# A change to a kernel

A Trainium2 kernel in Tile. Each change is traced through the code before it is run; then its result is given, and at the end why.

## The inputs

From the reference program:

~~~python
D_MODEL = 1024
BATCH = 1
SEQ = 256
DEPTH = 1
N_META = 16
D_MIX = 2 * D_MODEL
SSD_HEAD_DIM = 64
SSD_HEADS = 24
D_SSD = SSD_HEADS * SSD_HEAD_DIM
SSD_GROUPS = 4
SSD_STATE = 128
SSD_CONV = 4
SSD_CHUNK = 128
D_XBC = D_SSD + 2 * SSD_GROUPS * SSD_STATE
D_SC = D_MIX - D_SSD
SC_CONV = 3
D_IN = D_SSD + D_XBC + SSD_HEADS + 3 * D_SC
PEER_HEADS = 8
PEER_KEYS = 128
PEER_EXPERTS = PEER_KEYS * PEER_KEYS
PEER_TOPK = 16
PEER_QDIM = 256
PEER_HALF = PEER_QDIM // 2
PEER_BLOCK = 512
EPS = 1e-6
DEPTH_2 = 2
N_A_LAYERS = DEPTH_2 // 2
N_B_LAYERS = DEPTH_2 - N_A_LAYERS
HG_EXPAND = 128
HG_HEADS = D_MODEL // HG_EXPAND
HG_DV = D_MODEL // HG_HEADS
HG_CHUNK = 32
ATT_HEAD_DIM = 64
ATT_Q_HEADS = D_MODEL // ATT_HEAD_DIM
ATT_KV_HEADS = 2
ATT_GROUP = ATT_Q_HEADS // ATT_KV_HEADS
WINDOW = 128
D_FF = 2816
CONV_WIDTH = 3
F32 = jnp.float32
_drawn_inputs = setup_inputs
def setup_inputs(seed=0):
    out = dict(first_inputs(seed))
    for name, value in second_inputs(seed + 1).items():
        if name != "x":
            out[name + "_2"] = value
    return out
def setup_inputs(seed=0):
    import zlib
    import numpy as np
    out = dict(_drawn_inputs(seed))
    spreads = {}
    factors = {'hg_norm_2': 3.036,
     'hg_lb_logits_2': 7.027,
     'hg_out_norm_2': 5.064,
     'kv_norm_2': 8.0,
     'attn_norm_2': 8.0,
     'attn_sinks_2': 83.793,
     'ffn_norm_2': 2.838,
     'ffn_conv_b_2': 4.368,
     'final_norm_2': 22.842}
    for name, (base, spread) in spreads.items():
        noise = np.random.default_rng([zlib.crc32(name.encode()), seed]).standard_normal(out[name].shape)
        drawn = base * np.exp(spread * noise) if base else spread * noise
        out[name] = __import__('jax').numpy.asarray(drawn.astype(out[name].dtype))
    for name, factor in factors.items():
        out[name] = (out[name] * factor).astype(out[name].dtype)
    return out
~~~

## The kernel

This version passes the check below. Parts that the changes do not touch are left out, as marked.

~~~python
import numpy as np
from contextlib import ExitStack
import concourse.bass as bass
import concourse.tile as tile
from concourse import mybir
import concourse._compat as _compat
def _quiet(msg, *args, **kwargs):
    pass
_compat.warn_once_per_call_stack = _quiet
_compat.log.warn_once_per_call_stack = _quiet
try:
    bass.log.warn_once_per_call_stack = _quiet
except Exception:
    pass
F = mybir.dt.float32
FR = mybir.dt.float32r
# ... lines 17 to 19 left out
OP = mybir.AluOpType
# ... lines 21 to 25 left out
_C = {}
def _consts():
    cols, off = [], 0
    def put(name, arr):
# ... lines 30 to 32 left out
        cols.append(arr)
# ... lines 34 to 39 left out
    put("tri", i[:, None] <= i[None, :])
    put("ugt", i[:, None] > i[None, :])
    second = off
    lev = [np.eye(128)]
    for l in range(7):
        s = 1 << l
        same = (i[:, None] // (2 * s)) == (i[None, :] // (2 * s))
        lev.append(same & ((i[:, None] // s) % 2 == 0) & ((i[None, :] // s) % 2 == 1))
# ... lines 48 to 59 left out
_po = 0
for _n, _w in (("ssd_norm", 12), ("hg_out_norm", 1),
               ("conv_w", 80), ("conv_b", 20), ("sc_w", 12), ("fw0", 66), ("fw1", 66),
               ("fb0", 22), ("fb1", 22), ("lb", 16)):
    _P[_n] = (_po, _w)
    _po += _w
# ... lines 66 to 71 stand in the diff
        return [(0, 0), (0, 1), (1, 0), (0, 2), (0, 3)]
    return [(0, i) for i in range(nq)] + [(1, i) for i in range(nq - 3)]
def layout(inp):
    g = {k: np.asarray(v) for k, v in inp.items()}
    def A(w, c0):
        w = w[:, c0:c0 + 128]
# ... lines 78 to 86 left out
    for what in MIX:
        if what == "d":
            ch.append(A(wdt, 0))
        elif what == "Z":
            ch += zc[zi:zi + 4]
            zi += 4
        elif what == "S":
# ... lines 94 to 113 left out
    for base in (2048, 3072):
        for n in range(2):
            for q in range(4):
                ch.append(Bc(w, base + n * 512, q))
# ... lines 118 to 120 left out
    for l in range(2):
        w = g["ffn_w_up_2"][l]
        ch = []
        for i in range(NFF):
            ch.append(A(w, i * 128))
            ch.append(A(w, 2816 + i * 128))
# ... lines 127 to 165 left out
GAINS = ("g_mix", "g_ffn", "g_final", "hg_norm", "ffn_norm0", "kv_norm", "attn_norm", "ffn_norm1",
         "final_norm")
def build(tc, a, out):
    nc = tc.nc
    top = ExitStack()
    with top:
        const = top.enter_context(tc.tile_pool(name="const", bufs=1))
        wsp = top.enter_context(tc.tile_pool(name="wsp", bufs=3))
# ... lines 174 to 178 left out
        areap = top.enter_context(tc.tile_pool(name="areap", bufs=1, reuse_waits="tile"))
# ... lines 180 to 194 left out
        class Pool:
            def __init__(self, lo, hi, bufs=1):
                self.off, self.hi, self.bufs, self.tags = int(lo * 1024), int(hi * 1024), bufs, {}
            def tile(self, shape, dtype, name=None, tag=None, bufs=None):
                bufs = bufs or self.bufs
                t = self.tags.get(tag or name)
                if t is None:
                    n = 4
                    for d in shape[1:]:
                        n *= d
                    n = (n + 31) // 32 * 32
                    t = self.tags[tag or name] = [[], 0, shape, dtype]
                    for _ in range(bufs):
                        t[0].append(place(self.off, shape, dtype, name))
                        self.off += n
                    assert self.off <= self.hi, (name, self.off, self.hi)
                slots, i, sh, dt_ = t
                assert sh[1:] == shape[1:] and dt_ == dtype, name
                t[1] = i + 1
                x = slots[i % len(slots)]
                return x[:shape[0]] if shape[0] < 128 else x
        V, S, PE, SP = nc.vector, nc.scalar, nc.tensor, nc.sync
        st = {"n": 0, "dma": 0, "split": 0, "done": 0}
        def link(engine, ins):
            if st.get("chain"):
# ... lines 220 to 224 left out
        def mm(o, l, r, start, stop_):
            st["mm"] = PE.matmul(o, l, r, start=start, stop=stop_)
            link("PE", st["mm"])
        def trp(o, x, idn):
            link("PE", PE.transpose(o, x, idn))
        def bank(tag):
            return ps.tile([128, 512], F, name=tag, tag=tag, bufs=4 if tag == "acc" else 2)
        def tied(ins):
            if st.get("tie"):
                tc.add_manual_dep(ins.ins, st["mm"].ins.name, mybir.DependencyInfo(
                    mybir.DependencyClass.NoSync, mybir.DependencyReason.SCHED_ONLY), reason="order")
            return ins
        def tt(o, x, y, op):
            link("V", tied(V.tensor_tensor(out=o, in0=x, in1=y, op=op)))
        def ts(o, x, s1, s2, op0, op1=None):
            if op1 is None:
# ... lines 241 to 245 left out
        def act(o, i, f, **kw):
            link("S", S.activation(o, i, f, **kw))
        def bcast_rows(ap, off, n):
            return bass.AP(tensor=ap.tensor, offset=ap.offset + off, ap=[[0, 128], [1, n]])
        def load_gain(pool, name):
            t = pool.tile([128, 1024], F, name="gain_" + name, bufs=1)
            SP.dma_start(t, bcast_rows(a["gains"], GAINS.index(name) * 1024, 1024))
            return t
        hr = Pool(56, 64)
        hres = hr.tile([128, 2, 1024], F, name="hres")
        xpp = Pool(0, 32, 2)
# ... lines 257 to 263 left out
        SP.dma_start(hres[:, 0], a["x"][:128])
        nc.gpsimd.memset(grow, 0.0)
        SP.dma_start(grow[:1], a["gains"][:1])
        SP.dma_start(cst[:, :128], a["cst"][:, :128])
# ... lines 268 to 275 left out
        def R(n):
            o_, w_ = _R[n]
            return rows[:, o_:o_ + w_]
        ident, iota = C("ident"), C("iota")
        xTh = const.tile([128, 8, 272], FR, name="xTh")
        xTl = const.tile([128, 8, 272], FR, name="xTl")
# ... lines 282 to 288 stand in the diff
        RAW, SA, HB = 4, 2, 3
# ... lines 290 to 299 stand in the diff
        def split_parts():
# ... lines 301 to 313 stand in the diff
                pump_dma()
            return (lambda: act(h, r, AF.Copy)), low
        def pump():
            while st["split"] < min(len(srcs), st["n"] + SA + 1):
                pump_split()
        def wnext():
            pump()
            return take()
        def take():
            n = st["n"]
            st["n"] += 1
            return hs.pop(n), ls.pop(n)
        posts, sides = [], []
        def post(lag, fn):
            posts.append((st["done"] + lag, fn))
        def run_posts(force=False):
            while True:
                due = [p for p in posts if force or p[0] <= st["done"]]
# ... lines 332 to 336 left out
        def add_side(gen, rate=1.0):
            sides.append([gen, rate, 0.0])
        def step_sides():
            for s in list(sides):
                s[2] += s[1]
                while s[2] > 0.0:
# ... lines 343 to 347 left out
                    s[2] -= 1.0 if c is None else c
        def tick():
            st["done"] += 1
            run_posts()
            step_sides()
        def drain():
            run_posts(True)
            while sides:
                step_sides()
                run_posts(True)
# ... lines 358 to 360 left out
        def mm_a(o, hl, rh, rl, c0, n):
            h, l = (x.rearrange("p (k c) -> p k c", k=8) for x in hl)
# ... lines 363 to 370 left out
        def mm_b(o, hl, xh, xl, k0, sl, first, last, nk=2):
            h, l = (x.rearrange("p (k c) -> p k c", k=nk) for x in hl)
            for j in range(nk):
                mm(o, xh[:, k0 + j, sl], h[:, j], first and j == 0, False)
                mm(o, xh[:, k0 + j, sl], l[:, j], False, False)
                mm(o, xl[:, k0 + j, sl], h[:, j], False, last and j == nk - 1)
        def wb(outs, xh, xl, k0, c0, first, last, gap=None):
            hl = wnext()
            for t in range(2):
                mm_b(outs[t], hl, xh, xl, k0, slice(c0 + t * 128, c0 + t * 128 + 128), first, last)
                if gap is not None:
                    gap()
            tick()
        def rstd_of(ssq, n, width, np_=128, eps=EPS, half=None):
# ... lines 385 to 388 left out
            if half is None:
# ... lines 390 to 393 left out
            for _ in range(3):
                if n <= 2:
                    for c in range(n):
                        c = slice(c, c + 1)
# ... lines 398 to 407 left out
        def tr_half(z, n, h, l, c0, np_=128, later=False):
            p = bank("tr").rearrange("p (k t) -> p k t", k=4)[:, :, :np_]
# ... lines 410 to 412 left out
            act(hh, p, AF.Copy)
            low = lambda: tt(l[:, 4 * n:4 * n + 4, c0:c0 + np_], p, hh.bitcast(F), OP.subtract)
# ... lines 415 to 417 left out
        def mm_ak(o, hl, rh, rl, c0, n, ks):
            h, l = (x.rearrange("p (k c) -> p k c", k=8) for x in hl)
# ... lines 420 to 424 left out
        def start_next(h, l, c0, nh, between):
# ... lines 426 to 433 left out
            st["done"] += nh
            return outs
        def scale_of(s2, r):
            rb = rbp.tile([128, 256], F, name="rb")
            if s2 is not None:
                V.tensor_copy(r, rstd_of(s2, 2, 1024))
            p = bank("sm")
# ... lines 441 to 444 left out
            act(rb, p[:, :256], AF.Copy)
            return rb
        def out_phase(pool, xh, xl, c0, ks, res, sets, nh, rs=None, gap=None):
# ... lines 448 to 450 left out
            def A(b, n, p):
                cc = slice(n * 512, n * 512 + 512)
# ... lines 453 to 495 left out
        def last_phase(pool, xh, xl, ks, res, rs, gain):
            ssb = small.tile([128, 2, 4], F, name="ssb4")
            nq = len(ks)
            def A(b, c0, c1, p, i):
                cc = slice(c0, c1)
# ... lines 501 to 504 left out
            for i, q in enumerate(ks):
# ... lines 506 to 512 left out
            parts = (((512, 1024, bank("acc")),), ((512, 768, bank("acc")), (768, 1024, bank("sm"))))
            def piece(hl, k0, b, part, first, last):
                c0, c1, o = part
                h, l = (x.rearrange("p (k c) -> p k c", k=2)[:, :, c0 - 512:c1 - 512] for x in hl)
                sl, o = slice(b * 128, b * 128 + 128), o[:, :c1 - c0]
                for j in range(2):
                    mm(o, xh[:, k0 + j, sl], h[:, j], first and j == 0, False)
                    mm(o, xh[:, k0 + j, sl], l[:, j], False, False)
                    mm(o, xl[:, k0 + j, sl], h[:, j], False, last and j == 1)
            for i, q in enumerate(ks[:-3]):
                hl = wnext()
                for b in range(2):
                    for part in parts[b]:
                        piece(hl, 2 * q, b, part, i == 0, False)
# ... lines 527 to 531 left out
            for b in range(2):
                for k, part in enumerate(parts[b]):
                    for i, hl in enumerate(hls):
                        piece(hl, 2 * ks[nq - 3 + i], b, part, False, i == 2)
# ... lines 536 to 544 left out
                act(zg[b][:, :512], zg[b][:, :512], AF.Copy, scale=r)
                S.dma_start(out[b * 128:(b + 1) * 128, :512], zg[b][:, :512])
                ts(zg[b][:, 512:], zg[b][:, 512:], r, None, OP.mult)
                SP.dma_start(out[b * 128:(b + 1) * 128, 512:], zg[b][:, 512:])
        pump_dma(1)
        SP.dma_start(hres[:, 1], a["x"][128:])
        pump_dma(2)
        SP.dma_start(metat, a["meta"])
        pump_dma()
        SP.dma_start(cst[:, 128:], a["cst"][:, 128:_CST1])
        SP.dma_start(pv, a["pv"])
        SP.dma_start(rows, bcast_rows(a["rows"], 0, 88))
        m1 = Pool(64, AREA)
        cstm = m1.tile([128, _CST2 - _CST1], F, name="cstm")
        SP.dma_start(cstm, a["cst"][:, _CST1:_CST2])
        tri, ugt = (cstm[:, _C[n][0] - _CST1:_C[n][0] - _CST1 + 128] for n in ("tri", "ugt"))
# ... lines 561 to 564 left out
        st["chain"] = True
        idle = bank("sm")
# ... lines 567 to 577 left out
        def products(i, t, part):
            h, l = (x.rearrange("p (k c) -> p k c", k=2) for x in hls[i])
            for k in range(2):
                sl = slice(T0 + t * 128, T0 + t * 128 + 128)
                mm(ppz[t], (xTl if part == 2 else xTh)[:, 2 * i + k, sl], (l if part == 1 else h)[:, k],
# ... lines 583 to 589 left out
        hls.append(take())
# ... lines 591 to 600 left out
        hls.append(take())
# ... lines 602 to 610 left out
        hls.append(take())
# ... lines 612 to 624 left out
        st["done"] += 3
        squares(xpp, metat, ss3[:16, 1:2], 16)
        st["chain"] = False
# ... lines 628 to 630 left out
            tr_half(norm_half(metat, rm[:16], n, 16), n, xTh, xTl, 0, 16)
        mx_ = Pool(0, 32)
        m2 = Pool(32, 56, 2)
        mixh = mx_.tile([128, 16, 256], FR, name="mixh")
        mixl = mx_.tile([128, 16, 256], FR, name="mixl")
        xbc = m1.tile([128, 20, 272], F, name="xbc")
# ... lines 637 to 642 stand in the diff
        btok = m1.tile([128, 2, 512], F, name="btok")
        cbm = m1.tile([128, 2, 4, 128], F, name="cbm")
        xw = m1.tile([128, 2, 1536], F, name="xw")
        xdt = m1.tile([128, 2, 1536], F, name="xdt")
        yy = m1.tile([128, 2, 1536], F, name="yy")
        hv = lambda t: t.rearrange("p (h d) -> p h d", d=64)
# ... lines 649 to 651 left out
        def dt_side(dtr):
            pdt = bank("sm")
# ... lines 654 to 664 left out
            tt(u, pdt3, R("dt_bias")[:, None, :].to_broadcast([128, 3, 24]), OP.add)
            ts(q, u, -1.0, None, OP.mult)
            tt(q, q, u, OP.max)
            act(e, q, AF.Exp, scale=-1.0)
# ... lines 669 to 676 left out
                tt(q, q, z2, OP.mult)
                ts(q, q, 2.0 / n, None, OP.add)
                if n in (11, 5):
                    yield
            tt(q, q, zz, OP.mult)
            V.memset(dt[:, 0], 0.0)
# ... lines 683 to 688 stand in the diff
                mm(pd[:, c * 24:c * 24 + 24], tri, aa[:, c + 1], True, True)
                mm(pd[:, 48 + c * 24:72 + c * 24], ugt, aa[:, c], True, True)
            mm(pd[:, 96:120], ones, aa[:, 1], True, True)
            yield
            act(ecs.rearrange("p c h -> p (c h)"), pd[:, :48], AF.Exp)
# ... lines 694 to 696 left out
        B0, B1 = slice(T0, T0 + 128), slice(T0 + 128, T0 + 256)
        gtab = dram.tile([128 * 128 * 128, 1], F, name="gtab")
        gtv = gtab.rearrange("(a c) o -> a (c o)", a=128)
        zero = m2.tile([128, 256], F, name="zero", bufs=1)
        V.memset(zero, 0.0)
        def zero_side():
            for i in range(16):
                yield
                SP.dma_start(gtv[:, i * 1024:(i + 1) * 1024].rearrange("a (k c) -> a k c", k=4),
                             zero[:, None, :].to_broadcast([128, 4, 256]))
        def ssd_group(g):
            cc = slice(g * 384, (g + 1) * 384)
            hh = slice(6 * g, 6 * g + 6)
            bc = lambda t, n=128: t[:n, :, None].to_broadcast([n, 6, 64])
            iB, iC, iX = g, 4 + g, 8 + 3 * g
            yield from wait(lambda: flag["dt"] and flag["x"] >= 5 * g + 4)
            pA = bank("tr")
            PE.transpose(pA[:16, :128], xbc[:, iB, :16], ident)
            PE.transpose(pA[:, 128:256], xbc[:, iB, B0], ident)
            pB = bank("tr")
            for j in range(3):
                PE.transpose(pB[:16, j * 128:(j + 1) * 128], xbc[:, iX + j, :16], ident)
            pC = bank("sm")
# ... lines 720 to 722 left out
            act(btok[:16, 0, g * 128:(g + 1) * 128], pA[:16, :128], AF.Copy)
            act(btok[:, 1, g * 128:(g + 1) * 128], pA[:, 128:256], AF.Copy)
            tt(hv(xw[:16, 0, cc]), hv(pB[:16, :384]), bc(dt[:, 0, hh], 16), OP.mult)
            tt(cbm[:, :, g], pC[:, :256].rearrange("p (c t) -> p c t", c=2),
               tri[:, None, :].to_broadcast([128, 2, 128]), OP.mult)
# ... lines 728 to 738 stand in the diff
                for j in range(3):
                    PE.transpose(p[:, j * 128:(j + 1) * 128], xbc[:, iX + j, sl], ident)
            ms0 = segm(0)
            yield
            for c, p in ((0, pD), (1, pE)):
                tt(hv(xdt[:, c, cc]), hv(p[:, :384]), bc(dt[:, c + 1, hh]), OP.mult)
                tt(hv(yy[:, c, cc]), hv(p[:, :384]), bc(R("d_skip")[:, hh]), OP.mult)
            def segs(ms, tag):
# ... lines 747 to 754 stand in the diff
            ms1 = segm(1)
            yield
            pl += segs(ms1, "tr")
            tt(hv(xw[:, 0, cc]), hv(xw[:, 0, cc]), bc(eds[:, 0, hh]), OP.mult)
            tt(hv(xw[:, 1, cc]), hv(xdt[:, 0, cc]), bc(eds[:, 1, hh]), OP.mult)
            yield
            lt = []
            for p in pl:
                x = m2.tile([128, 3, 128], F, name="lt", bufs=4)
                act(x, p[:, :384].rearrange("p (h t) -> p h t", h=3), AF.Exp)
                lt.append(x)
            yield
            for i in range(4):
                tt(lt[i], lt[i], cbm[:, i // 2, g][:, None, :].to_broadcast([128, 3, 128]), OP.mult)
            pS0, pS1 = bank("sm"), bank("sm")
# ... lines 770 to 772 left out
            pr0 = m2.tile([128, 384], F, name="pr0", bufs=1)
            pr1 = m2.tile([128, 384], F, name="pr1", bufs=1)
            act(pr0, pS0[:, :384], AF.Copy)
            tt(hv(pr1), hv(pS0[:, :384]), bc(etot[:, hh]), OP.mult)
            tt(pr1, pr1, pS1[:, :384], OP.add)
            def ydiag(c):
                p = bank("tr")
# ... lines 780 to 786 left out
            po0, po1 = bank("sm"), bank("sm")
# ... lines 788 to 790 left out
            for c, py, po in ((0, py0, po0), (1, py1, po1)):
                yt = m2.tile([128, 384], F, name="yt")
# ... lines 793 to 798 left out
            for c in range(2):
                tt(yy[:, c, cc], yy[:, c, cc], zsil[:, c, cc], OP.mult)
                yt = m2.tile([128, 384], F, name="yt")
# ... lines 802 to 804 left out
            for c in range(2):
                act(yy[:, c, cc], yy[:, c, cc], AF.Copy, scale=r[:, c:c + 1])
            yield
            pF, pG = bank("tr"), bank("tr")
# ... lines 809 to 814 left out
            for j in range(3):
                p = (pF[:, :256], pF[:, 256:], pG[:, :256])[j]
                k = 3 * g + j
                gn = P("ssd_norm")[:, k:k + 1]
                act(mixh[:, k], p, AF.Copy, scale=gn)
                stt(mixl[:, k], p, gn, mixh[:, k].bitcast(F), OP.mult, OP.subtract)
# ... lines 821 to 824 left out
        def xbc_chunk(g, j):
# ... lines 826 to 828 left out
            def fn():
                t = xbc[:, c]
                act(t, pp, AF.Identity, scale=cw[:, c, 3:4], bias=cb[:, c:c + 1])
# ... lines 832 to 853 left out
        def dt_chunk():
# ... lines 855 to 857 left out
            def fn():
                act(dtr, ptd[:24], AF.Copy)
                add_side(dt_side(dtr))
            post(1, fn)
        def sc_chunks(i):
            pc = bank("acc")[:, :258]
            wa(pc, xTh, xTl, T0 - 2, 258)
            cs_ = m2.tile([128, 258], F, name="sccs")
            post(1, lambda pc=pc, cs_=cs_: act(cs_, pc, AF.Copy))
            px = bank("acc")[:, :258]
            wa(px, xTh, xTl, T0 - 2, 258)
            ac = m2.tile([128, 256], F, name="scac")
# ... lines 870 to 877 left out
            def fn(pb=pb, ac=ac, i=i):
                tt(ac, pb, ac, OP.mult)
                act(mixh[:, 12 + i], ac, AF.Copy)
            post(1, fn)
            post(2, lambda ac=ac, i=i: tt(mixl[:, 12 + i], ac, mixh[:, 12 + i].bitcast(F), OP.subtract))
        add_side(zero_side(), 0.5)
        z_chunk()
        si = 0
        for what in MIX[1:]:
            if what == "d":
                dt_chunk()
            elif what == "Z":
                for _ in range(4):
                    z_chunk()
            elif what == "S":
                sc_chunks(si)
                si += 1
            else:
                for j in range(5):
                    xbc_chunk(int(what), j)
                add_side(ssd_group(int(what)))
        drain()
        xq = Pool(64, 80)
        xqh = xq.tile([128, 8, 256], FR, name="xqh")
        xql = xq.tile([128, 8, 256], FR, name="xql")
        nzp = Pool(32, 56)
        gffn = load_gain(nzp, "g_ffn")
        heads, s2 = out_phase(nzp, mixh, mixl, 0, (6, 7, 0, 1, 2, 3, 4, 5), hres, [(gffn, xqh, xql, 0)], 3)
        hsp = dram.tile([128, 2, 1024], F, name="hsp")
# ... lines 907 to 922 stand in the diff
                if lo < j1 and ts_ < te:
                    if i not in hparts:
                        hparts[i] = p.tile([128, 128 - HA, 128], F, name=f"hactB{i}")
                    r.append((slice(lo - j0, j1 - j0), slice(ts_ - t0, te - t0),
                              hparts[i][:, lo - HA:j1 - HA, ts_ - (i - 1) * 128:te - (i - 1) * 128]))
            return r
# ... lines 929 to 936 left out
        scores = Pool(112, 128).tile([128, 32, 128], F, name="scores")
        def score(tb, c):
            return scores[:, tb * 16 + c]
        def q_post(c, pp, qs, extra=0):
            def f1():
                act(qs[:, 128:384], pp, AF.Copy)
            def f2():
                p = bank("sm")[:, :256].rearrange("p (b k) -> p b k", b=2)
                for b in range(2):
                    mm(p[:, b], qs[:, 128 + b * 128:256 + b * 128], qs[:, :128], True, True)
                def f3():
                    for b in range(2):
                        act(score(b, c), p[:, b], AF.Copy, scale=rq[:, b:b + 1])
# ... lines 950 to 969 left out
        def topk2(tb):
# ... lines 971 to 976 left out
            for r, n, c0, nr in ((0, 16, 0, 1), (1, 8, 16, 1), (2, 5, 24, 1), (3, 4, 29, 1), (4, 3, 33, 1),
                                 (5, 2, 36, 3), (8, 1, 42, 8)):
                shp = [128, 8, nr, n]
                tt(cd[:, :, c0:c0 + nr * n].rearrange("p h (r s) -> p h r s", r=nr),
                   vr[:, :, 0, r:r + nr, None].to_broadcast(shp),
                   vr[:, :, 1, None, :n].to_broadcast(shp), OP.add)
# ... lines 983 to 989 left out
            tt(gt, best, best[:, :, 0:1].to_broadcast([128, 8, 16]), OP.subtract)
# ... lines 991 to 996 left out
            tt(pf[:, 1], place_f, pf[:, 1], OP.subtract)
            for c0, n in ((16, 16), (24, 8), (29, 5), (33, 4), (36, 3), (38, 2), (40, 2), (42, 2)):
# ... lines 999 to 1001 left out
                tt(pf[:, 1], pf[:, 1], step_f, OP.subtract)
# ... lines 1003 to 1007 left out
            tt(gt, gt, gs_[:, :, None].to_broadcast([128, 8, 16]), OP.mult)
            yield
            isel = ih.bitcast(F).rearrange("p (s h) r -> p s h r", s=2)
            for h2 in range(4):
                for s in range(2):
                    eq = gp.tile([128, 8, 64], F, name="cdw", bufs=1)
                    eq = eq.rearrange("p h c -> p (h c)").rearrange("p (h k r) -> p h k r", h=2, k=16)
                    hh = slice(2 * h2, 2 * h2 + 2)
                    tt(eq, iota[:, None, None, :16].to_broadcast([128, 2, 16, 16]),
                       pf[:, s, hh, :, None].to_broadcast([128, 2, 16, 16]), OP.is_equal)
                    yield 0.6
                    tt(eq, eq, ir[:, hh, s, None, :].to_broadcast([128, 2, 16, 16]), OP.mult)
# ... lines 1020 to 1031 left out
            pt = bank("tr")
            for j, src in enumerate((isel[:, 0], isel[:, 1], gt)):
# ... lines 1034 to 1041 left out
        def scatter(h):
            before, head = list(last), []
            for r in range(16):
                c = slice(h * 16 + r, h * 16 + r + 1)
# ... lines 1046 to 1051 left out
                head.append(ins)
            last[:] = head
        def g_side(tb):
            ab, pm = None, None
            for t4 in range(tb * 32, tb * 32 + 34):
                if pm is not None:
# ... lines 1058 to 1060 left out
                    for jj, _, hv_ in Hact(0, J, *tsl):
# ... lines 1062 to 1068 left out
                if ab is not None:
                    q4, A_, B_ = ab
                    pg = bank("sm").rearrange("p (t j) -> p t j", t=4)
# ... lines 1072 to 1075 left out
                if t4 < tb * 32 + 32:
# ... lines 1077 to 1083 left out
                    act(oA, oA, AF.Relu, scale=-1.0, bias=ones[:, 0:1])
                    ab = (t4, oA, oB)
                if late is not None and late[1] < 128:
                    pg, J, tsl = late
                    for jj, _, hv_ in Hact(J, 128, *tsl):
                        act(hv_.rearrange("p j t -> p t j"), pg[:, :, J + jj.start:J + jj.stop], AF.Copy)
                yield 1.2 + 0.004 * ust["J"]
        def paced(gen, rate, tie=False):
            while True:
                st["tie"] = tie
                c = next(gen, 0)
                st["tie"] = False
                if c == 0:
                    return
                yield (1.0 if c is None else c) / rate
# ... lines 1099 to 1104 left out
        skp = Pool(0, 16, 8)
        def sk_load(c):
            qs = skp.tile([128, 384], F, name="qs")
            SP.dma_start(qs[:, :128], a["sk"][c])
            return qs
        rq = rstd_of(s2, 2, 1024)
        def u_norm():
            for b in range(2):
                for n in range(2):
                    cc = slice(n * 512, n * 512 + 512)
# ... lines 1115 to 1118 left out
        add_side(u_norm())
        add_side(peer_side())
# ... lines 1121 to 1130 left out
        def u_post(j2, pp):
            def f1():
                T = ust["T"]
                if T > 128:
                    act(pp[:, :, 128:T], pp[:, :, 128:T], AF.Gelu)
                    def f2():
                        for _, tsl, hv_ in Hact(2 * j2, 2 * j2 + 2, 128, T):
                            tt(hv_, pp[:, :, 128 + tsl.start:128 + tsl.stop], hv_, OP.mult)
                    post(1, f2)
                for t0, t1 in ((0, 256),) if T == 128 else ((0, 128), (T, 256)):
                    for _, tsl, hv_ in Hact(2 * j2, 2 * j2 + 2, t0, t1):
                        act(hv_, pp[:, :, t0 + tsl.start:t0 + tsl.stop], AF.Gelu)
                ust["J"] = 2 * j2 + 2
            post(1, f1)
        gtp = Pool(144, AREA, 2)
        gts = {}
        def g_load(j2):
            gts[j2] = gtp.tile([128, 2, 128], F, name="gts")
            ins = nc.gpsimd.dma_start(gts[j2].rearrange("p j t -> p (j t)"), gtv[:, j2 * 256:(j2 + 1) * 256])
            after(ins, last)
            tc.add_manual_dep(ins.ins, st["mm"].ins.name, mybir.DependencyInfo(
                mybir.DependencyClass.NoSync, mybir.DependencyReason.SCHED_ONLY), reason="order")
        for j2 in range(64):
            if j2 == 61:
                g_load(0)
                g_load(1)
            if j2 == 46:
                while ust["topk"] < 1:
                    step_sides()
            pp = bank("acc").rearrange("p (j t) -> p j t", j=2)
            for j in range(2):
                wa(pp[:, j], xTh, xTl, T0, 256)
# ... lines 1163 to 1179 stand in the diff
            wts[j2] = (wth, wtl)
        def v_mm(j, hl, t, ns=(0, 1)):
            h, l = hl
            wth, wtl = (x[:, j % 2, t * 128:t * 128 + 128] for x in wts[j // 2])
            for n in ns:
                c_ = slice(n * 512, n * 512 + 512)
                mm(pacc[t * 2 + n], wth, h[:, c_], j == 0, False)
                mm(pacc[t * 2 + n], wth, l[:, c_], False, False)
            for n in ns:
                c_ = slice(n * 512, n * 512 + 512)
# ... lines 1190 to 1198 stand in the diff
                SP.dma_start(hold, hsp)
# ... lines 1200 to 1216 stand in the diff
        rbp = Pool(60, 62.25)
        ssv = small.tile([128, 2, 2, 2], F, name="ssv")
        zs = {}
        def v_A(b, n):
            cc = slice(n * 512, n * 512 + 512)
            tt(hold[:, b, cc], hold[:, b, cc], pacc[b * 2 + n], OP.add)
            z = zs[b, n] = nzp.tile([128, 512], F, name="zh0", bufs=4)
            tt(z, hold[:, b, cc], gn["hg_norm"][:, cc], OP.mult)
        def v_B(b, n):
            tr_half(zs[b, n], n, xTh, xTl, T0 + b * 128)
        def v_C(b, n):
            cc = slice(n * 512, n * 512 + 512)
            sq = nzp.tile([128, 512], F, name="sqs", bufs=1)
            act(sq, hold[:, b, cc], AF.Square, accum_out=ssv[:, 0, n, b:b + 1])
            tt(hres2[:, b, cc], hold[:, b, cc], gn["g_final"][:, cc], OP.mult)
            sq = nzp.tile([128, 512], F, name="sqs", bufs=1)
            act(sq, hres2[:, b, cc], AF.Square, accum_out=ssv[:, 1, n, b:b + 1])
        for i, hl in enumerate(hls):
            for t in range(2):
                v_mm(125 + i, hl, t, (0,))
        st["done"] += 3
        v_A(0, 0)
        v_A(1, 0)
        for i, hl in enumerate(hls):
            for t in range(2):
                v_mm(125 + i, hl, t, (1,))
# ... lines 1243 to 1265 left out
        for b in range(2):
            act(hres2[:, b], hres2[:, b], AF.Copy, scale=r1[:, b:b + 1])
        hres = hres2
        lev = C("lev").rearrange("p (l t) -> p l t", l=8)
        hg = Pool(62.25, AREA)
# ... lines 1271 to 1277 left out
        tt(lbe, lbl, lbm[:, None, :].to_broadcast([128, 2, 8]), OP.subtract)
# ... lines 1279 to 1283 left out
        vt = hold
        gsil = hg.tile([128, 2, 1024], F, name="gsil")
        oo = hg.tile([128, 2, 1024], F, name="oo")
        oh = hg.tile([128, 8, 256], FR, name="ohh")
        ol = hg.tile([128, 8, 256], FR, name="ohl")
# ... lines 1289 to 1295 left out
        hf = {"q": -1, "v": -1, "g": -1, "o": -1}
# ... lines 1297 to 1305 left out
        def q_post2(h, pp):
            hb, hi = divmod(h, 4)
            def f1():
                tt(HC[hb][:, hi], pp, rb, OP.mult)
                act(HC[hb][:, hi], HC[hb][:, hi], AF.Silu)
                hf["q"] = h
            post(1, f1)
        def lev_pe(key, qry):
            r = []
            for b in range(2):
                p = bank("sm")
# ... lines 1317 to 1319 left out
                r.append(p.rearrange("p (h t) -> p h t", h=4))
            return r
        def lev_put(hb, l, pr):
            m_ = lev[:, l][:, None, :].to_broadcast([128, 4, 128])
            for b in range(2):
                if l == 0:
                    tt(SC2[hb][b], pr[b], m_, OP.mult)
                else:
                    V.copy_predicated(SC2[hb][b], m_.bitcast(U32), pr[b])
        def hg_batch(hb):
            yield from wait(lambda: hf["q"] >= 4 * hb + 3)
# ... lines 1331 to 1336 left out
            fl = lambda t: t.rearrange("p h n -> p (h n)")
            T = fl(HF[hb])
            for l in range(7):
# ... lines 1340 to 1345 left out
                qv = fl(HQ[hb]).rearrange("p (m two s) -> p m two s", two=2, s=s)
                kv = fl(HK[hb]).rearrange("p (m two s) -> p m two s", two=2, s=s)
                tt(qv[:, :, 1], qv[:, :, 1], Tv[:, :, 0, None].to_broadcast([128, m, s]), OP.mult)
                tt(kv[:, :, 0], kv[:, :, 0], Tv[:, :, 1, None].to_broadcast([128, m, s]), OP.mult)
# ... lines 1350 to 1360 left out
        def hg_outs(hb):
            yield from wait(lambda: hf["v"] >= hb)
# ... lines 1363 to 1384 left out
            yield from wait(lambda: hf["g"] >= hb)
            for b in range(2):
                tt(oo[:, b, cc], oo[:, b, cc], gsil[:, b, cc], OP.mult)
            for k2 in (2 * hb, 2 * hb + 1):
# ... lines 1389 to 1393 left out
                gn = P("hg_out_norm")[:, 0:1]
# ... lines 1395 to 1422 left out
        drain()
# ... lines 1424 to 1427 left out
            fl_ = f1.tile([128, NFF, 256], FR, name="fl")
# ... lines 1429 to 1559 left out
        for i in range(8):
            pq = bank("acc")[:, :256]
# ... lines 1562 to 1589 left out
~~~

## The check

Each version is built for the chip and then run in the instruction-level simulator with its race detector on. The run must end, and the outputs must be finite and agree with the reference within bounds. A version can fail by a data race, a semaphore race, a deadlock, NaN or inf, wrong values, a read of memory that it has not written, or a refusal by the build. The simulator fills memory that was never written with NaN and refuses most reads of bytes that still belong to an earlier tile. Tile gives a tile its slot at its first write; tiles of one tag take their slots in the order in which the code first writes them, while other ready work may be reordered; a deadlock over slots is found when the kernel is built.

## Change 1, to the kernel above

~~~diff
--- before.py
+++ after.py
@@ -66,6 +66,7 @@
 _R = {"dt_bias": (0, 24), "a_log": (24, 24), "d_skip": (48, 24), "sinks": (72, 16)}
 PAIR = [(i + 1, i + 3, i + 4, i + 5) for i in range(4)]
 PAIR += [(5, 7, 8, 9), (6, 8.5, 9, 9.5), (7, 9.5, 10, 10.5), (8, 10, 10.5, 11)]
+SEVEN = (40, 112, 8)
 MIX = "Zd0Z1Z2S3SSS"
 def half_order(nq):
     if nq == 4:
@@ -282,7 +283,13 @@
         srcs = []
         for n, cnt in (("w_in", 45), ("w_out", 16), ("w_q", 16), ("u", 128)):
             srcs += [a[n][i] for i in range(cnt)]
-        srcs += [a["v"][:, i] for i in range(128)]
+        vseq = [("c", j) for j in range(SEVEN[0])]
+        for j in range(*SEVEN):
+            vseq += [("u0", j), ("c", j + 2), ("u1", j), ("c", j + 3), ("u2", j), ("c", j + 4), ("u3", j)]
+            vseq += [("c", j + i) for i in (5, 6, 7)]
+        vseq += [("c", j) for j in range(SEVEN[1], 128)]
+        srcs += [a["v"][:, j] if k == "c" else (k, a["v"][:, j:j + 2]) for k, j in vseq]
+        n_v = len(srcs)
         for n, cnt in (("hg_in", 32), ("hg_out", 8), ("up0", 44), ("dn0", 22), ("w_kv", 2),
                        ("w_aq", 8), ("w_ao", 8), ("up1", 44), ("dn1", 22)):
             srcs += [a[n][i] for i in range(cnt)]
@@ -290,10 +297,38 @@
         raws, hs, ls, spare = {}, {}, {}, {}
         def pump_dma(n=RAW):
             while st["dma"] < min(len(srcs), st["split"] + n):
-                t = wsp.tile([128, 1024], F, name="raw", tag="raw", bufs=RAW)
-                SP.dma_start(t, srcs[st["dma"]])
-                raws[st["dma"]] = t
+                x, i = srcs[st["dma"]], st["dma"]
                 st["dma"] += 1
+                if type(x) is not tuple:
+                    t = raws[i] = wsp.tile([128, 1024], F, name="raw", tag="raw", bufs=RAW)
+                    SP.dma_start(t, x)
+                elif x[0] == "u0":
+                    t = seven()["r"].tile([128, 4, 512], F, name="rawp")
+                    for n in range(2):
+                        SP.dma_start(t[:, 2 * n:2 * n + 2], x[1][:, :, n * 512:n * 512 + 512])
+                    raws[i] = t
+        sv = {}
+        def seven():
+            if not sv:
+                sv.update(r=Pool(0, 16, 2), t=Pool(16, 24), a=Pool(24, 31), z=Pool(136, 138))
+            return sv
+        def unit(k, i):
+            if k == "u0":
+                sv["raw"] = raws.pop(i)
+            r = sv["raw"]
+            fl = lambda t: t.rearrange("p n c -> p (n c)")
+            if k == "u0":
+                return fl(r[:, :2]), 1024
+            if k == "u1":
+                return r[:, 3], 512
+            if k == "u2":
+                t = sv["t1"] = seven()["t"].tile([128, 2, 512], F, name="sum1")
+                tt(t, r[:, 0:4:3], r[:, 2:3].to_broadcast([128, 2, 512]), OP.add)
+                return fl(t), 1024
+            t = seven()["t"].tile([128, 2, 512], F, name="sum2")
+            tt(t[:, 0], sv["t1"][:, 0], r[:, 3], OP.add)
+            tt(t[:, 1], t[:, 0], r[:, 1], OP.add)
+            return fl(t), 1024
         def pump_split():
             for f in split_parts():
                 f()
@@ -301,13 +336,18 @@
             i = st["split"]
             if i >= len(srcs):
                 return ()
+            w = 1024
+            if type(srcs[i]) is tuple:
+                r, w = unit(srcs[i][0], i)
+            else:
+                r = raws.pop(i)
             if i in spare:
                 h, l = (spare[i].tile([128, 1024], FR, name=f"{n}{i}") for n in ("wh", "wl"))
             else:
                 h = wsp.tile([128, 1024], FR, name="wh", tag="wh", bufs=HB)
                 l = wsp.tile([128, 1024], FR, name="wl", tag="wl", bufs=HB)
-            r = raws.pop(i)
             hs[i], ls[i] = h, l
+            h, l = h[:, :w], l[:, :w]
             st["split"] += 1
             def low():
                 tt(l, r, h.bitcast(F), OP.subtract)
@@ -637,6 +677,9 @@
         zsil = m1.tile([128, 2, 1536], F, name="zsil")
         dt = m1.tile([128, 3, 24], F, name="dt")
         aa = m1.tile([128, 3, 24], F, name="aa")
+        aah = m2.tile([128, 2, 24], FR, name="aah", bufs=1)
+        aal = m2.tile([128, 2, 24], F, name="aal", bufs=1)
+        ugtr = m2.tile([128, 128], FR, name="ugtr", bufs=1)
         ecs = m1.tile([128, 2, 24], F, name="ecs")
         eds = m1.tile([128, 2, 24], F, name="eds")
         etot = m1.tile([128, 24], F, name="etot")
@@ -683,6 +726,9 @@
             stt(dt[:, 1:3], u[:, 1:3], 0.0, q[:, 1:3], OP.max, OP.add)
             stt(dt[:16, 0], u[:16, 0], 0.0, q[:16, 0], OP.max, OP.add)
             stt(aa, dt, -1.0, ea[:, None, :].to_broadcast([128, 3, 24]), OP.mult, OP.mult)
+            act(ugtr, ugt, AF.Copy)
+            act(aah, aa[:, 1:], AF.Copy)
+            tt(aal, aa[:, 1:], aah.bitcast(F), OP.subtract)
             yield
             pd = bank("sm")
             for c in range(2):
@@ -728,11 +774,14 @@
             def segm(c):
                 r = []
                 for hf in range(2):
-                    m_ = m2.tile([128, 3, 128], F, name="segm", bufs=4)
+                    h0 = g * 6 + hf * 3
+                    mh = m2.tile([128, 3, 128], FR, name="segh")
+                    ml = m2.tile([128, 3, 128], FR, name="segl")
                     for j in range(3):
-                        h0 = g * 6 + hf * 3 + j
-                        act(m_[:, j], ugt, AF.Copy, scale=aa[:, c + 1, h0:h0 + 1])
-                    r.append(m_)
+                        act(mh[:, j], tri, AF.Copy, scale=aah.bitcast(F)[:, c, h0 + j:h0 + j + 1])
+                    tt(ml, tri[:, None, :].to_broadcast([128, 3, 128]),
+                       aal[:, c, h0:h0 + 3, None].to_broadcast([128, 3, 128]), OP.mult)
+                    r.append((mh, ml))
                 return r
             pD, pE = bank("tr"), bank("tr")
             for p, sl in ((pD, B0), (pE, B1)):
@@ -747,8 +796,8 @@
                 r = []
                 for hf in range(2):
                     p = bank(tag)
-                    for j in range(3):
-                        mm(p[:, j * 128:(j + 1) * 128], ms[hf][:, j], tri, True, True)
+                    for k in range(2):
+                        mm(p[:, :384], ugtr, ms[hf][k].rearrange("p h t -> p (h t)"), k == 0, k == 1)
                     r.append(p)
                 return r
             pl = segs(ms0, "sm")
@@ -907,16 +956,17 @@
         SP.dma_start(hsp, hres)
         tp = Pool(128, AREA)
         gp = tp
-        HA = 96
-        ha, hb0, hb1 = Pool(0, 96), Pool(96, 112), Pool(112, 128)
+        HA, HZ = 96, 32
+        hz, ha, hb0, hb1 = Pool(0, HZ), Pool(HZ, 96), Pool(96, 112), Pool(112, 128)
         hparts = {}
         def Hact(j0, j1, t0, t1):
             r = []
-            if j0 < min(j1, HA) and t0 < t1:
-                if 0 not in hparts:
-                    hparts[0] = ha.tile([128, HA, 256], F, name="hactA")
-                je = min(j1, HA)
-                r.append((slice(0, je - j0), slice(0, t1 - t0), hparts[0][:, j0:je, t0:t1]))
+            for k, p, a0, a1 in (("z", hz, 0, HZ), ("a", ha, HZ, HA)):
+                ja, je = max(j0, a0), min(j1, a1)
+                if ja < je and t0 < t1:
+                    if k not in hparts:
+                        hparts[k] = p.tile([128, a1 - a0, 256], F, name="hactA")
+                    r.append((slice(ja - j0, je - j0), slice(0, t1 - t0), hparts[k][:, ja - a0:je - a0, t0:t1]))
             lo = max(j0, HA)
             for i, p in ((1, hb0), (2, hb1)):
                 ts_, te = max(t0, (i - 1) * 128), min(t1, i * 128)
@@ -1163,17 +1213,32 @@
             u_post(j2, pp)
         drain()
         wp = Pool(128, 136, 2)
-        spare[333] = Pool(136, 144)
+        spare[n_v] = Pool(136, 144)
         pacc = [bank("acc") for _ in range(4)]
         wts = {}
         def w_split(j2):
-            wth = wp.tile([128, 2, 256], FR, name="wth")
-            wtl = wp.tile([128, 2, 256], FR, name="wtl")
             g = gts.pop(j2)
             for _, tsl, hv_ in Hact(2 * j2, 2 * j2 + 2, 0, 128):
                 tt(hv_, hv_, g, OP.mult)
             if j2 + 2 < 64:
                 g_load(j2 + 2)
+            if 2 * j2 in range(*SEVEN):
+                p = seven()["a"]
+                sh, sl = (p.tile([128, 7, 128], FR, name=n) for n in ("sevh", "sevl"))
+                (b0,), (b1,) = (Hact(2 * j2, 2 * j2 + 2, t * 128, t * 128 + 128) for t in range(2))
+                b0, b1 = b0[2], b1[2]
+                z = sv["z"].tile([128, 4, 128], F, name="sevz")
+                tt(z[:, 0], b1[:, 0], b1[:, 1], OP.subtract)
+                tt(z[:, 2], b0[:, 0], b1[:, 0], OP.subtract)
+                tt(z[:, 1], z[:, 0], b0[:, 0], OP.subtract)
+                tt(z[:, 3], z[:, 1], b0[:, 1], OP.add)
+                for c, x in ((slice(0, 2), b0), (slice(2, 3), b1[:, 1:]), (slice(3, 7), z)):
+                    act(sh[:, c], x, AF.Copy)
+                    tt(sl[:, c], x, sh[:, c].bitcast(F), OP.subtract)
+                wts[j2] = (sh, sl)
+                return
+            wth = wp.tile([128, 2, 256], FR, name="wth")
+            wtl = wp.tile([128, 2, 256], FR, name="wtl")
             for _, tsl, hv_ in Hact(2 * j2, 2 * j2 + 2, 0, 256):
                 act(wth[:, :, tsl], hv_, AF.Copy)
                 tt(wtl[:, :, tsl], hv_, wth[:, :, tsl].bitcast(F), OP.subtract)
@@ -1190,9 +1255,42 @@
                 mm(pacc[t * 2 + n], wtl, h[:, c_], False, j == 127)
         b2 = Pool(0, 62)
         gn = {}
+        pq = [bank(t) for t in ("tr", "tr", "sm", "sm")]
+        UNITS = {"u0": ((0, pq[0]), (1, pacc[0])), "u1": ((6, pacc[1]),), "u2": ((3, pq[1]), (5, pq[3])),
+                 "u3": ((4, pq[2]), (2, pacc[2]))}
+        def u_mm(k, j, hl):
+            h, l = hl
+            for n, (i, o) in enumerate(UNITS[k]):
+                c_ = slice(n * 512, n * 512 + 512)
+                sh, sl = (x[:, i] for x in wts[j // 2])
+                own = any(o is x for x in pq)
+                mm(o, sh, h[:, c_], own and j == SEVEN[0], False)
+                mm(o, sh, l[:, c_], False, False)
+                mm(o, sl, h[:, c_], False, own and j == SEVEN[1] - SEVEN[2])
+        def combine():
+            p = Pool(62, 66)
+            u2, u3 = (p.tile([128, 512], F, name=n) for n in ("u2", "u3"))
+            P1, P5, P6, P7 = pq
+            at_b = lambda b, n: hold[:, b, n * 512:n * 512 + 512]
+            for o, x, y, op in ((u2, P1, None, None), (u2, u2, P6, OP.add), (u3, u2, P7, OP.add),
+                                (at_b(0, 0), at_b(0, 0), P1, OP.add),
+                                (at_b(0, 1), at_b(0, 1), P5, OP.add),
+                                (at_b(1, 1), at_b(1, 1), P5, OP.add),
+                                (at_b(0, 1), at_b(0, 1), u2, OP.subtract),
+                                (at_b(1, 0), at_b(1, 0), u3, OP.add),
+                                (at_b(1, 1), at_b(1, 1), u3, OP.subtract)):
+                if y is None:
+                    act(o, x, AF.Copy)
+                else:
+                    tt(o, x, y, op)
+                yield 0.5
         w_split(0)
-        for j in range(125):
-            if j == 97:
+        need = []
+        for k, j in vseq:
+            if j // 2 not in need:
+                need.append(j // 2)
+        for k, j in vseq[:-3]:
+            if j == SEVEN[1]:
                 hold = b2.tile([128, 2, 1024], F, name="hold")
                 hres2 = b2.tile([128, 2, 1024], F, name="hres2")
                 cst2 = b2.tile([128, _CST.shape[1] - _CST2], F, name="cst2")
@@ -1200,17 +1298,24 @@
                 SP.dma_start(cst2, a["cst"][:, _CST2:])
                 for g in ("g_final", "hg_norm"):
                     gn[g] = load_gain(b2, g)
-            if j in (103, 107, 111, 115, 119):
-                g = GAINS[4 + (j - 103) // 4]
+                add_side(combine(), 1.0)
+            if j in (116, 118, 120, 122, 124):
+                g = GAINS[4 + (j - 116) // 2]
                 gn[g] = load_gain(b2, g)
-            if j == 105:
+            if j == 118:
                 tt(gn["hg_norm"], gn["hg_norm"], gn["g_final"], OP.mult)
             hl = wnext()
-            for t in range(2):
-                v_mm(j, hl, t)
+            if k == "c":
+                for t in range(2):
+                    v_mm(j, hl, t)
+            else:
+                u_mm(k, j, hl)
             tick()
-            if j % 2 == 0 and j // 2 + 1 < 64:
-                w_split(j // 2 + 1)
+            if k == "u0" or k == "c" and j % 2 == 0:
+                i = need.index(j // 2)
+                if i + 1 < len(need):
+                    w_split(need[i + 1])
+        drain()
         pump()
         hls = [take() for _ in range(3)]
         nzp = Pool(50, 62)
~~~

### Trace

1. The diff, hunk by hunk.
 - `SEVEN = (40, 112, 8)`: a constant.
 - `srcs`: the v entries become `vseq`, with tuples for pairs. `n_v` is added.
 - `pump_dma`, `seven`, `unit`, `split_parts`: new tiles rawp (0-16 KiB), sum1/sum2 (16-24), sevh/sevl (24-31) and sevz (136-138).
 - m2: tiles aah, aal, ugtr. `segm`/`segs` now build a split moving operand against `ugtr`.
 - Hact: hactA is cut at expert 32.
 - `w_split`: a seven-block form. `spare` is keyed by `n_v`.
 - `pq`: two "tr" and two "sm" banks. `u_mm` and `combine` (62-66 KiB) are new.
 - v loop: b2 is now placed at j=112, gains load at 116..124, and a `drain()` follows the loop.

2. `vseq` count: c 0..39 gives 40, nine groups of 10 give 90, and c 112..127 gives 16, so 146 in all. Each group covers pair (j, j+1) by four units and j+2..j+7 by c. Before v there are 45+16+16+128 = 205 sources. The old index of the first hg_in was 205+128 = 333; now it is 351 = `n_v`. After `vseq[:-3]`, n = 348, `pump()` splits up to 351, and three takes follow, all c 125..127. The spare entry therefore meets the first hg_in, as before.

3. `pump_dma`: does `for n in range(2)` overwrite the parameter n? Yes; after a u0 the loop tests against `split + 1`. At the first u0 (v index 40) split is about 37, so the loop stops at 41. The next call starts again with n=4. DMA is four ahead there, so no split finds `raws` empty. No prefetch is lost: with n=4 the loop would stop at 37+4=41 too.

4. Algebra. Let a,b = experts j, j+1 for token block 0, and c,d for block 1; e,f = row j halves 0,1, and g,h = row j+1 halves. rawp is (e, g, f, h). sevh holds a, b, d, c−d, c−d−a, a−c, b+c−d−a.
 - u0: P1=ae to pq0, bg to pacc0.
 - u1: r[:,3]=h, so (b+c−d−a)h goes to pacc1.
 - u2: `r[:, 0:4:3]` plus f gives (e+f, h+f). P5=(c−d)(e+f) to pq1, P7=(a−c)(f+h) to pq3.
 - u3: e+f+h, then +g. P6=(c−d−a)(e+f+h) to pq2, d(e+f+g+h) to pacc2.
 
 `combine` uses u2=P1+P6 and u3=u2+P7=(c−d)e−d(f+h).
 - Block (0,0): ae+bg.
 - Block (0,1): P5−u2 = af+ah−(c−d)h; with pacc1 this is af+bh.
 - Block (1,0): pacc2+u3 = ce+dg.
 - Block (1,1): P5−u3 = (c−d)f+df+dh = cf+dh.
 
 All four are right, and pacc3 needs no unit.

5. Accumulation flags. pacc starts at j==0, a c entry that comes first in `vseq`, and stops at 127. Each pq bank starts at j=40 on its first matmul and stops at 112−8=104, the last group. Each group owns a whole bank, so no `first_mm` clears another's bits, which the Trainium skill's PSUM page warns of. Banks: acc 4, tr 2, sm 2. Does anything else want tr or sm while pq lives? `drain()` precedes pq, the loop's only side is `combine`, and the new `drain()` precedes `v_A`/`v_B`. pq[3] is written before pq[2], but both sm slots are free to them. Every `combine` instruction has one PSUM input at most.

6. Space of the new pools: rawp 2×8192 = 16 KiB; sums 2×4096 = 8 KiB; sevh+sevl 2×3584 = 7168 = 7 KiB; sevz 2048; u2+u3 4 KiB. Each fits its pool.

7. Overlap in 0-32 KiB. hz holds experts 0..31. With p v chunks taken, DMA reaches below p+7, so rawp's first DMA comes at p=34. The last hz read is `w_split(15)`, issued after j=28. sum1 comes at a later split. sevh is first written in `w_split(20)`, after c 38. All follow hz's last access. sevz at 136-138 lies under spare's 136-144; spare is split only after chunk 348, while sevz ends with `w_split(52)`. wp uses 128-136.

8. b2 at j=112: all units are multiplied by then (u3 of 104 precedes c 109). The "a" tile, experts 32..95, is last read in `w_split(47)`. hb0 and hb1 stay at 96-128. `combine`'s 62-66 lies over "a" too, already dead. Its ninth step is reached by the drain at the latest, before rbp (60-62.25) and hg are placed.

9. `w_split` order. `need` is 0..63. Is sevh (one buffer) overwritten early? `w_split(24)` runs after c 46, and u3 of 40 came before c 45. wth slots: 21 and 22 take both, 23 takes 21's after c 43, and 25 takes 22's after c 45. `(b0,), (b1,)`: for j=40..88 one piece from "a"; for j=96, 104 the t-range picks one of hb0/hb1, since 128<128 is false. One piece each, [128,2,128]. The split at 32 is even, so no pair straddles it. g_side's consumers take `jj`; part of their body is left out, but such loops already handled several pieces.

10. Splitting units. `unit("u0")` pops the DMAed rawp, and u1..u3 read `sv["raw"]`. Next group's rawp uses the other slot. sum1 is read by u3's split before the next u2 writes it. u1 is 512 wide and `h[:, :w]` matches; its only unit reads columns 0:512.

11. Segment sums. Old: lhsT = ugt·a, rhs = tri. New: lhsT = ugtr, rhs = tri·a, the same sum over k. The high part is exact because tri is 0/1; the low part is rounded once. aah[:, c] matches aa[:, c+1]. Width 384 fits one bank, and start/stop is k==0/k==1. aah, aal and ugtr are written in dt_side before the flag on which `ssd_group` waits. segh has two slots: segm(0) fills both, `segs(ms0)` reads them, and only then comes segm(1). Could another group's generator interleave? Groups are several chunks apart, and lt, with four slots all used by one group, spans a longer stretch in each group, so the window is no tighter than an existing one.

12. m2 space, limit 24576 bytes: zero 1024, segh/segl 6144, lt 6144, pr0/pr1 3072, yt 3072, sccs 2112, scac 2048, giving 23616. The new aah, aal and ugtr add 896, giving 24512, 64 below the limit. segm's old four slots were the same 6144. A further m2 tile in omitted lines would break the assert; none is printed, and dt_side's temporaries (288 bytes each) could not all have fitted in m2 before either. This stays the open risk.

13. Values. Sums across expert and token blocks add fp32-level rounding, and the high/low split keeps the operands; only low×low is dropped. Top-k is already decided before v. No fault is certain.

14. Forecast: it passes. The riskiest access is the rawp DMA over hz, closed by `w_split(15)` after j=28 against a first DMA at p=34. Behind it stand the m2 total and accuracy.

Verdict before the run: it passes the check (chance of passing: 79 in 100).

### Result

The version passed the check. It also gave the right result on a Trainium2 chip.

## Why change 1 passed

A near version deadlocked:

~~~text
DeadlockException: Deadlock detected!
Tile rawp_9213 (needed by I-9215, InstDMACopy from kernel.py::308) is waiting for a slot of tag 'area_72_133' of pool 'areap' (bufs=1); live tiles on the bytes of that tag's free slots: hactA_3470.
Tile rawp_9214 (needed by I-9409, InstDMACopy from kernel.py::308) is waiting for a slot of tag 'area_72_134' of pool 'areap' (bufs=1); live tiles on the bytes of that tag's free slots: hactA_3470.
Tile rawp_10636 (needed by I-10638, InstDMACopy from kernel.py::308) is waiting for a slot of tag 'area_72_150' of pool 'areap' (bufs=1); live tiles on the bytes of that tag's free slots: hactA_3470.
[cut]
~~~

From that version to this one (the hunks that bear on the fault; 8 others are left out):

~~~diff
--- before.py
+++ after.py
@@ -67,5 +67,5 @@
 PAIR = [(i + 1, i + 3, i + 4, i + 5) for i in range(4)]
 PAIR += [(5, 7, 8, 9), (6, 8.5, 9, 9.5), (7, 9.5, 10, 10.5), (8, 10, 10.5, 11)]
-SEVEN = (32, 120, 8)
+SEVEN = (40, 112, 8)
 MIX = "Zd0Z1Z2S3SSS"
 def half_order(nq):
@@ -310,7 +310,6 @@
         sv = {}
         def seven():
-            o = 0 if st["n"] < n_v - 50 else 62
-            if sv.get("o") != o:
-                sv.update(o=o, r=Pool(o, o + 16, 2), t=Pool(o + 16, o + 24), a=Pool(o + 24, o + 31))
+            if not sv:
+                sv.update(r=Pool(0, 16, 2), t=Pool(16, 24), a=Pool(24, 31), z=Pool(136, 138))
             return sv
         def unit(k, i):
@@ -958,14 +957,15 @@
         tp = Pool(128, AREA)
         gp = tp
-        HA = 96
-        ha, hb0, hb1 = Pool(0, 96), Pool(96, 112), Pool(112, 128)
+        HA, HZ = 96, 32
+        hz, ha, hb0, hb1 = Pool(0, HZ), Pool(HZ, 96), Pool(96, 112), Pool(112, 128)
         hparts = {}
         def Hact(j0, j1, t0, t1):
             r = []
-            if j0 < min(j1, HA) and t0 < t1:
-                if 0 not in hparts:
-                    hparts[0] = ha.tile([128, HA, 256], F, name="hactA")
-                je = min(j1, HA)
-                r.append((slice(0, je - j0), slice(0, t1 - t0), hparts[0][:, j0:je, t0:t1]))
+            for k, p, a0, a1 in (("z", hz, 0, HZ), ("a", ha, HZ, HA)):
+                ja, je = max(j0, a0), min(j1, a1)
+                if ja < je and t0 < t1:
+                    if k not in hparts:
+                        hparts[k] = p.tile([128, a1 - a0, 256], F, name="hactA")
+                    r.append((slice(ja - j0, je - j0), slice(0, t1 - t0), hparts[k][:, ja - a0:je - a0, t0:t1]))
             lo = max(j0, HA)
             for i, p in ((1, hb0), (2, hb1)):
~~~

The change lays new tiles over the area of the expert activations while later experts are still in use. `rawp` is placed by `r=Pool(0, 16, 2)` and must be filled while later experts still wait to be multiplied. `hz, ha, hb0, hb1 = Pool(0, HZ), Pool(HZ, 96)` keeps it right: experts 0..31 form a tile of their own. Their last read is `w_split(15)`, issued after j=28; the first `rawp` DMA is issued at j=34 (34+6=40, `SEVEN[0]`). The sums at 16-24 KiB and `sevh`/`sevl` at 24-31 come later still. The only new tiles over the tile for experts 32..95 are `u2` and `u3` of `combine` at 62-66, first written from `j == SEVEN[1]` on, after that tile's last read in `w_split(47)`.

The near version had one `hactA` of 96 experts over 0-96 KiB. The message shows `rawp_9213` and `rawp_9214` waiting for a slot while `hactA_3470` is live on its bytes. `rawp_10636`, likely the placement at 62 KiB, waits for it too. That tile is freed only after `w_split` reads expert 95. Those later splits likely wait for `wp` or `sevh` slots, freed by matmuls that need the weights in `rawp`, so the wait closes on itself. The rule comes from the message: a slot stays taken while any tile on its bytes is live, however dead the part that is overlaid.

The trace in hindsight. The forecast was right. Step 7 decided it: it set the first `rawp` DMA (p=34) against the last read of experts 0..31 (after j=28), and step 14 named that as the riskiest access. Recounts agree: 146 v entries, 205+146=351, 24512 of 24576 bytes in m2, and the seven-product algebra of all four output blocks. Steps 9, 11 and 12 leaned on left-out lines: the body of `g_side`, the setting of the dt flag, and further m2 tiles. Step 11 also guessed how far apart the groups run. The pass settles the m2 total and the accuracy for this check, and the chip run gave the right result too.

To carry over. When a new tile is placed over part of a large live tile in a hand-placed area, check that the whole old tile's last access, read or write, comes before the new tile's first write, and needs nothing that the new tile feeds. If only part is dead, check that this part is a tile of its own.
